# A change to a kernel

A Trainium2 kernel in raw Bass. Each change is traced through the code before it is run; then its result is given, and at the end why.

## The inputs

From the reference program:

~~~python
D_MODEL = 1024
BATCH = 1
SEQ = 256
DEPTH = 2
DEC_BATCH = 8
DEC_SEQ = 1
PAST_LEN = 1024
PAGE_SIZE = 128
BRANCH_W = D_MODEL // 2
HEAD_DIM = 64
ROPE_THETA = 500000.0
EPS = 1e-6
NEG = -1e30
FORCE = 1e9
Q_BLOCK = 128
HG_HEADS = 4
HG_K = BRANCH_W // HG_HEADS
HG_V = BRANCH_W // HG_HEADS
HG_CHUNK = 64
DSA_HEADS = BRANCH_W // HEAD_DIM
DSA_KV_HEADS = 2
IDX_HEADS = 8
IDX_DIM = 64
DSA_TOPK = 256
NSA_HEADS = BRANCH_W // HEAD_DIM
NSA_KV_HEADS = 2
CMP_BLOCK = 32
CMP_STRIDE = 16
CMP_HIDDEN = HEAD_DIM
SEL_BLOCK = 64
SEL_TOPN = 16
WINDOW = 512
DSA_KV_W = DSA_KV_HEADS * HEAD_DIM
NSA_KV_W = NSA_KV_HEADS * HEAD_DIM
IN_SPLITS = (
    HG_HEADS * HG_K, HG_HEADS * HG_K, HG_HEADS * HG_V, BRANCH_W,
    DSA_HEADS * HEAD_DIM, DSA_KV_W, DSA_KV_W, IDX_HEADS * IDX_DIM, IDX_DIM, IDX_HEADS, BRANCH_W,
    NSA_HEADS * HEAD_DIM, NSA_KV_W, NSA_KV_W, NSA_KV_W, NSA_KV_W, NSA_KV_W, NSA_KV_W, NSA_HEADS * 3, BRANCH_W,
    D_MODEL, D_MODEL, D_MODEL,
)
def setup_inputs(seed: int = 0) -> dict:
    key = jax.random.key(seed)
    ks = jax.random.split(key, 20)
    nrm = lambda k, shape, scale: scale * jax.random.normal(k, shape, jnp.float32)
    n_pages = PAST_LEN // PAGE_SIZE
    n_used = DEC_BATCH * n_pages
    n_phys = n_used + (n_used + 3) // 4
    page_table = jax.random.permutation(ks[2], n_phys)[:n_used].reshape(DEC_BATCH, n_pages).astype(jnp.int32)
    wc = min(WINDOW, PAST_LEN)
    return {
        'x_prompt': nrm(ks[0], (BATCH, SEQ, D_MODEL), 1.0),
        'x_sample': nrm(ks[1], (DEC_BATCH, DEC_SEQ, D_MODEL), 1.0),
        'cache_kv': nrm(ks[3], (DEPTH, n_phys, PAGE_SIZE, CACHE_W), 1.0),
        'page_table': page_table,
        'state_win': nrm(ks[4], (DEPTH, DEC_BATCH, wc, WIN_W), 1.0),
        'state_hgrn': nrm(ks[5], (DEPTH, DEC_BATCH, HG_HEADS, HG_K, HG_V), 0.3),
        'norm_g': 1.0 + nrm(ks[6], (DEPTH, D_MODEL), 0.02),
        'w_in': nrm(ks[7], (DEPTH, D_MODEL, IN_COLS), D_MODEL ** -0.5),
        'hgrn_lb_logits': nrm(ks[8], (DEPTH, HG_HEADS * HG_K), 0.5),
        'hgrn_onorm_g': 1.0 + nrm(ks[9], (DEPTH, HG_HEADS * HG_V), 0.02),
        'dsa_qk_norm_g': 1.0 + nrm(ks[10], (DEPTH, 2, HEAD_DIM), 0.02),
        'dsa_idx_k_norm_g': 1.0 + nrm(ks[11], (DEPTH, IDX_DIM), 0.02),
        'nsa_qk_norm_g': 1.0 + nrm(ks[12], (DEPTH, 4, HEAD_DIM), 0.02),
        'nsa_cmp_pe': nrm(ks[13], (DEPTH, 2, CMP_BLOCK, HEAD_DIM), 0.1),
        'nsa_cmp_w1': nrm(ks[14], (DEPTH, 2, CMP_BLOCK * HEAD_DIM, CMP_HIDDEN), (CMP_BLOCK * HEAD_DIM) ** -0.5),
        'nsa_cmp_b1': nrm(ks[15], (DEPTH, 2, CMP_HIDDEN), 0.01),
        'nsa_cmp_w2': nrm(ks[16], (DEPTH, 2, CMP_HIDDEN, HEAD_DIM), CMP_HIDDEN ** -0.5),
        'w_branch': nrm(ks[17], (DEPTH, 3, BRANCH_W, D_MODEL), BRANCH_W ** -0.5),
        'w_out': nrm(ks[18], (DEPTH, D_MODEL, D_MODEL), D_MODEL ** -0.5),
    }
def setup_inputs(seed=0):
    import zlib
    import numpy as np
    out = dict(_drawn_inputs(seed))
    spreads = {}
    factors = {'hgrn_onorm_g': 5.776,
     'dsa_qk_norm_g': 7.088,
     'dsa_idx_k_norm_g': 6.094,
     'nsa_qk_norm_g': 4.405,
     'nsa_cmp_pe': 5.228,
     'nsa_cmp_b1': 43.758}
    for name, (base, spread) in spreads.items():
        noise = np.random.default_rng([zlib.crc32(name.encode()), seed]).standard_normal(out[name].shape)
        drawn = base * np.exp(spread * noise) if base else spread * noise
        out[name] = jnp.asarray(drawn.astype(out[name].dtype))
    for name, factor in factors.items():
        out[name] = (out[name] * factor).astype(out[name].dtype)
    return out
~~~

## The kernel

This version passes the check below. Parts that the changes do not touch are left out, as marked.

~~~python
import numpy as np
import concourse.bass as bass
from concourse import mybir
from contextlib import ExitStack
F32 = mybir.dt.float32
I32 = mybir.dt.int32
ALU = mybir.AluOpType
ACT = mybir.ActivationFunctionType
AXX = mybir.AxisListType.X
D = 1024
LP = 256
NS = 8
# ... lines 13 to 18 left out
HD = 64
# ... lines 20 to 239 left out
def hybrid_step(nc, x_cols, pages_kv, page_table, state_win, win_k, win_v, state_hgrn, weights, small_w, cmp_w1,
                const, gate_rows, y_cols, z_keys, z_vals, p_hgrn, s_win, s_hgrn):
    ctx = ExitStack()
    with ctx:
# ... lines 244 to 320 left out
        AT = at(25472, 3, 4, 128)
# ... lines 322 to 372 left out
        lvl = K("levels").rearrange("p (l t) -> p l t", l=8).bitcast(I32)
        causal = K("causal")
        ps = ctx.enter_context(nc.psum_tensor("ps", [128, 8, 512], F32))
# ... lines 376 to 453 left out
        cosb = lambda n: K("cos").unsqueeze(1).to_broadcast([128, n, LT])
        sinb = lambda n: K("sin").unsqueeze(1).to_broadcast([128, n, LT])
        halves = (slice(0, HD), slice(HD, 128))
        HEADS = (0, 4, 1, 5, 2, 6, 3, 7)
        eight = [slice(32 * h, 32 * h + NS) for h in range(4)]
        all4 = slice(0, 96 + NS)
        quarter = [slice(32 * h, 32 * h + 32) for h in range(4)]
        seq_cols = slice(LP, LT)
# ... lines 462 to 486 left out
        def load_index_keys(engine, l, pair, pages):
            for i in range(NPG):
                for h in range(2):
                    if (2 * pair + h, i) in pages:
                        engine.dma_start(ikT[halves[h], pair, i * PAGE:(i + 1) * PAGE], page_of("index", l, pages[2 * pair + h, i]))\
# ... lines 492 to 512 left out
        def _(sp):
# ... lines 514 to 516 left out
            for l in range(DEPTH):
                l1 = bass.ds(l, 1)
                def send(name):
# ... lines 520 to 523 left out
                    if at_ >= NSLOT:
# ... lines 525 to 527 left out
                        elif old[0] == "m":
# ... lines 529 to 619 left out
        def _(pool):
# ... lines 621 to 625 left out
            for l in range(DEPTH):
# ... lines 627 to 642 left out
                for u, h2 in enumerate(halves):
                    for kv, z in enumerate((Z_NCK, Z_NCV)):
                        for g, h in enumerate(halves):
# ... lines 646 to 685 left out
        def _(pe):
# ... lines 687 to 697 left out
            for l in range(DEPTH):
                def project(name, only=None):
# ... lines 700 to 704 left out
                    for j, job in enumerate(jobs):
# ... lines 706 to 732 left out
                        elif job[0] == "S":
# ... lines 734 to 756 left out
                    last.then_inc(grp_p.sem, grp_p.mark(f"ss {name}"))
                for name in FRONT:
                    if name in SLAB_OF:
                        project(name)
                    else:
                        group(name)
                project("hf0")
                group("ss nq")
                project("hf1")
                project("hq0", 0)
                pe.wait_ge(grp_v.sem, grp_v(l, "zr nq"))
                for t in range(3):
                    n = 128 if t < 2 else NS
                    cols = slice(t * 128, t * 128 + n)
                    for i, z in enumerate((Z_DV, Z_NSV, Z_NWV)):
                        last = nc.tensor.transpose(ps[0:n, 2 + t, 128 * i:128 * i + 128], Z[:, z, cols], ident)
                last.then_inc(rows_p.sem, rows_p.mark("rows"))
                project("hq0", 1)
                pe.wait_ge(rows_a.sem, rows_a(l, "rows"))
                for t in range(2):
                    last = nc.tensor.transpose(ps[:, 2, t * NH:t * NH + NH], Z[0:NH, Z_IW, t * 128:t * 128 + 128], ident[0:NH, 0:NH])
                last.then_inc(pidx_p.sem, pidx_p.mark("iw"))
                def dots(n):
                    if n >= 2:
                        pe.wait_ge(pidx_a.sem, pidx_a(l, f"relu {n - 2}"))
                    h = HEADS[n]
                    r, j, bank = halves[h // 4], h % 4, 4 + n % 2
                    mm(ps[:, bank, 0:128], Z[r, Z_IQ + j, 0:128], Z[r, Z_IK, 0:128], start=True, stop=True)
                    mm(ps[:, bank, 128:384], Z[r, Z_IQ + j, 128:256], Z[r, Z_IK, 0:256], start=True, stop=True)\
                        .then_inc(pidx_p.sem, pidx_p.mark(f"dot {n}"))
                def key_scores(pair):
                    for i in range(2):
                        pe.wait_ge(ik_in[pair][i], (l + 1) * NPG * 16)
                    for i, h2 in enumerate(halves):
                        last = mm(ps[h2, 6, :], QI[:, pair * ROWS:(pair + 1) * ROWS], ikT[:, pair, i * 512:i * 512 + 512],
                                  start=(pair == 0), stop=(pair == 3))
                    last.then_inc(skey_p.sem, skey_p.mark(f"dot {pair}"))
                dots(0)
                dots(1)
                pe.wait_ge(sidx_v.sem, sidx_v(l, "iwd"))
                iwd = iwD.rearrange("p s h -> p (s h)")
                mm(ps[0:NS, 3, 0:64], ones[0:NS, 0:NS], iwd, start=True, stop=True)
                mm(ps[0:NS, 3, 64:128], Z[0:HD, Z_IK, seq_cols], QF[0:HD, 0, :], start=True, stop=True)
                for h2 in halves:
                    last = mm(ps[h2, 6, 0:NS], iwd, ones[0:NS, 0:NS], start=True, stop=True)
                last.then_inc(sidx_p.sem, sidx_p.mark("iwb"))
                pe.wait_ge(pidx_a.sem, pidx_a(l, "iw"))
                pe.wait_ge(sidx_a.sem, sidx_a(l, "new"))
                dots(2)
                dots(3)
                project("hq1", 0)
                dots(4)
                dots(5)
                pe.wait_ge(sidx_v.sem, sidx_v(l, "iws"))
                key_scores(0)
                dots(6)
                dots(7)
                project("hq1", 1)
                pe.wait_ge(pidx_a.sem, pidx_a(l, f"relu {NH - 1}"))
                key_scores(1)
                project("hi0")
                key_scores(2)
                project("hi1", 0)
                key_scores(3)
                project("hi1", 1)
                gates = iter(GATE_JOBS)
                mixes = iter(range(NMIX))
                def arrived(name):
                    slot, use, dmas = SLOT_AT[name]
                    pe.wait_ge(slab_in[slot], (l * SLOT_DMAS[slot] + dmas) * 16)
                    return slab_view(name)
                def mix(bank, after=None):
                    n = next(mixes)
                    if after is not None:
                        pe.wait_ge(mx_a.sem, mx_a(l, f"m {after}"))
                    a, d = n // KD, n % KD
                    v = arrived(f"m{a}{d // 2}")
                    for k in range(KD):
                        last = mm(ps[:, bank, 0:LT], v[:, k, (d % 2) * 128:(d % 2) * 128 + 128], hT[:, k, :], start=(k == 0), stop=(k == KD - 1))
                    last.then_inc(mx_p.sem, mx_p.mark(f"m {n}"))
# ... lines 837 to 842 stand in the diff
                        last = mm(ps[:, 2 + t, h * 128:h * 128 + 128], kT[:, h, t * 128:t * 128 + 128], Zq[:, h, t * 128:t * 128 + 128], start=True, stop=True)
                last.then_inc(hg_p.sem, hg_p.mark("a diag"))
                pe.wait_ge(sidx_a.sem, sidx_a(l, "relu"))
                for q in range(4):
                    h2 = halves[q // 2]
                    last = mm(ps[eight[q], 7, 0:NQ], iwS[h2], RI[h2, (q % 2) * NQ:(q % 2) * NQ + NQ], start=True, stop=True)
                last.then_inc(sidx_p.sem, sidx_p.mark("flat"))
                for i in range(8):
                    pe.wait_ge(hg_v.sem, hg_v(l, f"m {i}"))
                    b = 4 if i % 2 == 0 else 2
                    m = M_[:, i % 2, :].rearrange("p (h t) -> p h t", h=4)
                    if i < 7:
                        if i:
# ... lines 856 to 863 stand in the diff
                    last.then_inc(hg_p.sem, hg_p.mark(f"a {i}"))
                    project(*next(gates))
                project(*next(gates))
                pe.wait_ge(hg_v.sem, hg_v(l, "a 6"))
                pe.wait_ge(sidx_v.sem, sidx_v(l, "flat"))
                pe.wait_ge(hg_a.sem, hg_a(l, "far"))
                pe.wait_ge(proj_free, l * NJOB + JOB_AT["hi1", 0] + 4)
                for h in range(4):
                    c = slice(h * 128, h * 128 + 128)
                    mm(ps[:, 6, c], HV[:, 0, c], AT[:, 0, h, :], start=True, stop=True)
                    mm(ps[:, 7, c], HV[:, 0, c], AT[:, 2, h, :], start=True, stop=False)
                    last = mm(ps[:, 7, c], HV[:, 1, c], AT[:, 1, h, :], start=False, stop=True)
                last.then_inc(hg_p.sem, hg_p.mark("o"))
                project(*next(gates))
                pe.wait_ge(hg_v.sem, hg_v(l, "m 8"))
                kf = M_[:, 0, :].rearrange("p (h t) -> p h t", h=4)
                for t in range(2):
                    for h in range(4):
                        last = nc.tensor.transpose(ps[:, 2 + t, h * 128:h * 128 + 128], kf[:, h, t * 128:t * 128 + 128], ident)
                last.then_inc(hg_p.sem, hg_p.mark("kfT"))
                for h in range(4):
                    last = mm(ps[eight[h], 5, 0:128], kT[:, h, seq_cols], ident, start=True, stop=True)
                last.then_inc(hg_p.sem, hg_p.mark("kd"))
                project(*next(gates))
                pe.wait_ge(hg_a.sem, hg_a(l, "kfT"))
                kft = M_[:, 1, :].rearrange("p (t c) -> p t c", t=2)
                for h in range(4):
                    c = slice(h * 128, h * 128 + 128)
                    mm(ps[:, 4, c], kft[:, 0, c], HV[:, 0, c], start=True, stop=False)
                    last = mm(ps[:, 4, c], kft[:, 1, c], HV[:, 1, c], start=False, stop=True)
                last.then_inc(hg_p.sem, hg_p.mark("sfin"))
                for h in range(4):
                    last = mm(ps[eight[h], 2, 0:NS], Zq[:, h, seq_cols], kT[:, h, seq_cols], start=True, stop=True)
                last.then_inc(hg_p.sem, hg_p.mark("qk"))
                project(*next(gates))
                pe.wait_ge(S_in, l * 16 + 16)
                pe.wait_ge(hg_v.sem, hg_v(l, "dqk"))
                pe.wait_ge(hg_a.sem, hg_a(l, "kd"))
                for s in range(NS):
                    for h in range(4):
                        mm(ps[eight[h], 5, 128:256], FQ[:, h, s * NS:(s + 1) * NS], S[:, s, h, :], start=(s == 0), stop=False)
                for h in range(4):
                    last = mm(ps[eight[h], 5, 128:256], dqk[eight[h], :], HVs[eight[h], :], start=False, stop=True)
                last.then_inc(hg_p.sem, hg_p.mark("od"))
                def outer(i):
                    for h in range(4):
                        last = mm(ps[:, (2, 3, 6, 7)[h], :], HK[eight[h], :], VD[eight[h], 4 * i:4 * i + 4, :], start=True, stop=True)
                    last.then_inc(hg_p.sem, hg_p.mark(f"kv {i}"))
                pe.wait_ge(hg_v.sem, hg_v(l, "vd"))
                outer(0)
                pe.wait_ge(hg_a.sem, hg_a(l, "od"))
                nc.tensor.transpose(ps[:, 4, all4], od[all4], ident[all4, all4]).then_inc(hg_p.sem, hg_p.mark("odT"))
                mix(0)
                pe.wait_ge(hg_v.sem, hg_v(l, "sn 0"))
                outer(1)
                pe.wait_ge(hg_a.sem, hg_a(l, "sq"))
                for i in range(3):
                    last = mm(ps[:, (4, 5, 1)[i], 0:352], ones, HSQ[:, i * 352:(i + 1) * 352], start=True, stop=True)
                last.then_inc(hg_p.sem, hg_p.mark("ss"))
                def scores(a, t):
                    _, zq, zk = attn[a]
                    for j in range(4):
                        for g, r in enumerate(halves):
                            q = Z[r, zq + j, t * 128:t * 128 + 128]
                            if t == 0:
                                last = mm(ps[:, g, j * 128:j * 128 + 128], q, Z[r, zk, 0:128], start=True, stop=True)
                            else:
                                last = mm(ps[:, 2 + 2 * g + j // 2, (j % 2) * 256:(j % 2) * 256 + 256], q, Z[r, zk, 0:256], start=True, stop=True)
                    last.then_inc(at_p.sem, at_p.mark(f"s {a}{t}"))
                pe.wait_ge(hg_a.sem, hg_a(l, "ln ss"))
                mixed(0)
                scores(0, 0)
                pe.wait_ge(hg_v.sem, hg_v(l, "sn 1"))
                scores(0, 1)
                mix(6)
                mix(7)
                mix(6, after=1)
                for a in range(3):
                    for t in range(2):
                        for g in range(2):
# ... lines 944 to 951 left out
                    for t in range(2):
# ... lines 953 to 959 left out
                        for kb in range(t + 1):
                            for g, r in enumerate(halves):
# ... lines 962 to 981 left out
                for t in range(2):
                    for h in (0, 4, 1, 5, 2, 6, 3, 7):
                        r, j = halves[h // 4], h % 4
# ... lines 985 to 997 left out
                for t in range(2):
                    for g, r in enumerate(halves):
# ... lines 1000 to 1005 left out
                for c in range(3):
                    if c:
                        pe.wait_ge(cp_v.sem, cp_v(l, f"gb {c - 1}"))
                    for j in range(4):
                        r = slice(32 * j, 32 * j + 24)
# ... lines 1011 to 1062 left out
                for a, (h, c) in enumerate(((halves[0], 0), (halves[1], 0), (halves[0], NS))):
# ... lines 1064 to 1081 left out
                mm(ps[halves[1], 3, 0:NSEL], PTc[0:NCS, :], K("cover", NCS), start=True, stop=True).then_inc(dc_p.sem, dc_p.mark("imp"))
# ... lines 1083 to 1086 left out
                mm(ps[halves[1], 3, 0:NSEL], K("group_sum")[halves[1], :], dr[halves[1], 0:NSEL], start=True, stop=True)\
# ... lines 1088 to 1152 left out
        def _(act):
# ... lines 1154 to 1162 left out
            for l in range(DEPTH):
# ... lines 1164 to 1178 left out
                def evacuate(name, only=None):
                    for j, job in enumerate(SLAB_OF[name][2]):
# ... lines 1181 to 1194 left out
                        if name == "ikw":
                            b, i, _ = SQUARES[Z_IK]
                            for h in halves:
# ... lines 1198 to 1223 left out
                for name in FRONT[2:]:
                    if name in SLAB_OF:
                        evacuate(name)
                    elif name[:2] == "ss":
# ... lines 1228 to 1281 left out
                copy(AT[:, 2, :, :], ps[:, 6, :].rearrange("p (h t) -> p h t", h=4)).then_inc(hg_a.sem, hg_a.mark("far"))
# ... lines 1283 to 1297 left out
                silu_gates(slice(0, 2))
# ... lines 1299 to 1324 left out
                for a in range(3):
                    for t, g in GH:
# ... lines 1327 to 1329 left out
                        elif t:
# ... lines 1331 to 1340 left out
                silu_gates(slice(2, 3))
# ... lines 1342 to 1362 left out
                for g, r in enumerate(halves):
# ... lines 1364 to 1369 left out
                def shift(p):
                    act.wait_ge(pg_p.sem, pg_p(l, f"u {2 * p + 1}"))
                    lo, hi = halves
# ... lines 1373 to 1392 left out
                for th in range(2):
                    copy(SW[0:ROWS, 256 * th:256 * th + 256], ps[halves[th], 2, 0:256], SCALE)
# ... lines 1395 to 1429 left out
        def _(ve):
# ... lines 1431 to 1454 left out
            def lower_bounds():
# ... lines 1456 to 1459 left out
                TT(lbl[:, 0:DEPTH, :], logits, st[:, 0:4].unsqueeze(1).to_broadcast([128, DEPTH, 4]), ALU.subtract).then_inc(lb_v, 1)
# ... lines 1461 to 1465 left out
                TT(lbl[:, 0:DEPTH, :], lbl[:, 0:DEPTH, :], st[:, 4:8].unsqueeze(1).to_broadcast([128, DEPTH, 4]), ALU.mult)
# ... lines 1467 to 1473 left out
            for l in range(DEPTH):
# ... lines 1475 to 1507 left out
                for g, h in enumerate(halves):
                    hh = slice(4 * g, 4 * g + 4)
# ... lines 1510 to 1520 left out
                TT(iwD, Z[0:NH, Z_IW, seq_cols].unsqueeze(2).to_broadcast([NH, NS, NH]), i8.unsqueeze(1).to_broadcast([NH, NS, NH]), ALU.mult)\
                    .then_inc(sidx_v.sem, sidx_v.mark("iwd"))
                ve.memset(QI, 0.0)
                ve.drain()
                qi = QI.rearrange("p (a x) -> p a x", a=4)
                for u, h2 in enumerate(halves):
                    for g, h in enumerate(halves):
                        TC(qi[h2, :, u * NH + 4 * g:u * NH + 4 * g + 4], Z[h, Z_IQ:Z_IQ + 4, LP + u:LT:2].rearrange("p j a -> p a j"))
                ve.wait_ge(sidx_p.sem, sidx_p(l, "iwb"))
                STT(iwS, ps[:, 6, 0:NS], IW_SCALE, K("own_s"), ALU.mult, ALU.mult)
                ve.drain().then_inc(sidx_v.sem, sidx_v.mark("iws"))
                for n, h in enumerate(HEADS):
                    ve.wait_ge(pidx_a.sem, pidx_a(l, f"relu {n}"))
                    for t, c in enumerate((slice(0, 128), slice(128, 384))):
                        STT(acc[:, c], RL[:, n % 2, c], iwP[:, t, h:h + 1], causal[:, c] if n == 0 else acc[:, c], ALU.mult, ALU.add)
                    ve.drain().then_inc(pidx_v.sem, pidx_v.mark(f"acc {n}"))
                def top_keys(c):
                    for _ in range(TOPK_P // 8):
                        nc.vector.max(top8[:, :], acc[:, c])
                        ve.drain()
                        nc.vector.match_replace(acc[:, c], top8[:, :], acc[:, c], taken)
                        ve.drain()
                ve.wait_ge(sidx_a.sem, sidx_a(l, "new"))
                TT(i2, i2, iwB[0:NS, :], ALU.mult)
                ve.drain()
                TT(i2, i2, K("seq_rows", NS), ALU.mult)
                ve.drain()
                ve.memset(scores_in[0:96, NQ:NQ + 1], taken)
                RED(scores_in[eight[3], NQ:NQ + 1], i2, AXX, ALU.add)
                ve.drain().then_inc(sidx_v.sem, sidx_v.mark("new"))
                top_keys(slice(0, 128))
                ve.wait_ge(hg_a.sem, hg_a(l, "gates"))
                for h in range(4):
                    TS(kT[:, h, :], kT[:, h, :], lb1[:, h:h + 1], None, ALU.mult)
                    TS(fT[:, h, :], fT[:, h, :], lb1[:, h:h + 1], lb[:, h:h + 1], ALU.mult, ALU.add)
                ve.memset(AT[:, 0:2, :, :], 0.0)
                ve.drain().then_inc(hg_v.sem, hg_v.mark("f"))
                top_keys(slice(128, 384))
                TS(msk, acc, taken, NEG, ALU.not_equal, ALU.mult)
                ve.drain()
                TT(msk, msk, causal, ALU.add)
                ve.drain().then_inc(pidx_v.sem, pidx_v.mark("mask"))
                ve.wait_ge(hg_a.sem, hg_a(l, "ln"))
                for h in range(4):
                    nc.vector.tensor_tensor_scan(cb[:, h, :], K("chunk_reset"), D_[:, h, :], 0.0, ALU.mult, ALU.add)
                ve.drain()
                DE = (E_, D_)
                q, k = Z[:, Z_HQ:Z_HQ + 4, 0:LP], kT[:, :, 0:LP]
                tot = cb.rearrange("p h (c t) -> p h c t", c=4)[:, :, :, 63]
                def decays(i):
                    d = DE[i % 2]
                    if i <= 6:
                        w = 1 << i
                        b = cb.rearrange("p h t -> p (h t)").rearrange("p (n z w) -> p n z w", z=2, w=w)
                        o = d.rearrange("p h t -> p (h t)").rearrange("p (n z w) -> p n z w", z=2, w=w)
                        mid = b[:, :, 0, w - 1:w].to_broadcast([128, 1024 // (2 * w), w])
                        TT(o[:, :, 0, :], mid, b[:, :, 0, :], ALU.subtract)
                        if i < 6:
                            TT(o[:, :, 1, :], b[:, :, 1, :], mid, ALU.subtract)
                        else:
                            TC(o[:, :, 1, :], b[:, :, 1, :])
                    else:
                        b = cb.rearrange("p h (c t) -> p h c t", c=4)
                        o = d.rearrange("p h (c t) -> p h c t", c=4)
                        T = lambda c: tot[:, :, c:c + 1].to_broadcast([128, 4, 64])
                        m = 4 if i == 8 else 2
                        TT(o[:, :, 0:m, :], tot[:, :, 0:m].unsqueeze(3).to_broadcast([128, 4, m, 64]), b[:, :, 0:m, :], ALU.subtract)
                        if i == 7:
                            TC(o[:, :, 2, :], b[:, :, 2, :])
                            TT(o[:, :, 3, :], b[:, :, 3, :], T(2), ALU.add)
                            ve.drain()
                            TT(o[:, :, 0, :], o[:, :, 0, :], T(1), ALU.add)
                        else:
                            TT(st[:, 0:4], tot[:, :, 3], tot[:, :, 2], ALU.add)
                            ve.drain()
                            TT(st[:, 4:8], st[:, 0:4], tot[:, :, 1], ALU.add)
                            TT(o[:, :, 2, :], o[:, :, 2, :], T(3), ALU.add)
                            TT(o[:, :, 1, :], o[:, :, 1, :], st[:, 0:4].unsqueeze(2).to_broadcast([128, 4, 64]), ALU.add)
                            ve.drain()
                            TT(o[:, :, 0, :], o[:, :, 0, :], st[:, 4:8].unsqueeze(2).to_broadcast([128, 4, 64]), ALU.add)
                    ve.drain().then_inc(hg_v.sem, hg_v.mark(f"d {i}"))
# ... lines 1602 to 1610 stand in the diff
                        x = unsorted if n else scores_in
                        nc.vector.max(sorted_[all4, 8 * n:8 * n + 8], x[all4])
                        ve.drain()
                        if n < TOPK_S // 8 - 1:
                            nc.vector.match_replace(unsorted[all4], sorted_[all4, 8 * n:8 * n + 8], x[all4], taken)
                            ve.drain()
                def best_of_pairs():
                    for a in (0, 2):
                        TC(pairs_[eight[a]], sorted_[eight[a + 1]])
                    ve.drain()
                    for a, best in ((0, ALU.max), (2, ALU.min)):
                        STT(sorted_[eight[a]], pairs_[eight[a]], -1.0, sorted_[eight[a]], ALU.mult, best)
                    ve.drain()
                def sort_pairs():
                    r, x, o = slice(0, 64 + NS), sorted_, pairs_
                    d = NQ // 2
                    while d:
                        xs, os = (v[r].rearrange("p (n z d) -> p n z d", z=2, d=d) for v in (x, o))
                        TT(os[:, :, 0, :], xs[:, :, 0, :], xs[:, :, 1, :], ALU.max)
                        TT(os[:, :, 1, :], xs[:, :, 0, :], xs[:, :, 1, :], ALU.min)
                        ve.drain()
                        x, o, d = o, x, d // 2
                def threshold():
                    one = eight[0]
                    TC(pairs_[one], sorted_[eight[2]])
                    for q in (1, 2):
                        ve.memset(scores_in[quarter[q], NQ:NQ + 1], -taken)
                    ve.drain()
                    STT(pairs_[one], pairs_[one], -1.0, sorted_[one], ALU.mult, ALU.max)
                    ve.drain()
                    RED(tkv[one, 0:1], pairs_[one], AXX, ALU.min)
                    ve.drain()
                    for q in range(1, 4):
                        TC(tkv[eight[q], 0:1], tkv[one, 0:1])
                    ve.drain()
                def compared(step):
                    if step == 0:
                        TS(dropped[all4], scores_in[all4], sgn[all4], tkv[all4, 0:1], ALU.mult, ALU.is_lt)
                    if step == 1:
                        TS(equal[all4], scores_in[all4], sgn[all4], tkv[all4, 0:1], ALU.mult, ALU.is_equal)
                    if step == 2:
                        ve.drain()
                        RED(tkv[all4, 2:3], dropped[all4], AXX, ALU.add)
                    if step == 3:
                        ve.drain()
                        RED(tkv[all4, 3:4], equal[all4], AXX, ALU.add)
                def limits(step):
                    one, counts = eight[0], tkv[0:NS, 4:12].rearrange("p (k q) -> p q k", q=4)
                    ve.drain()
                    if step == 0:
                        for q in range(4):
                            TC(counts[:, q, :], tkv[eight[q], 2:4])
                    if step == 1:
                        RED(tkv[one, 1:2], tkv[one, 4:12], AXX, ALU.add)
                    if step == 2:
                        TS(tkv[one, 1:2], tkv[one, 1:2], float(TOPK_S - 4 * (NQ + 1)), None, ALU.add)
                    if 3 <= step <= 5:
                        q = step - 2
                        TT(tkv[one, 3 + q:4 + q], tkv[one, q if q == 1 else 2 + q:q + 1 if q == 1 else 3 + q], tkv[one, 7 + q:8 + q], ALU.subtract)
                    if step == 6:
                        for q in range(1, 4):
                            TC(tkv[eight[q], 1:2], tkv[one, 3 + q:4 + q])
                def dropped_ties(step):
                    ve.drain()
                    if step == 0:
                        nc.vector.tensor_tensor_scan(rank[all4], ones[all4, 0:1].to_broadcast([96 + NS, NQ + 1]), equal[all4], 0.0, ALU.mult, ALU.add)
                    if step == 1:
                        STT(equal[all4], rank[all4], tkv[all4, 1:2], equal[all4], ALU.is_gt, ALU.mult)
                    if step == 2:
                        TT(dropped[all4], dropped[all4], equal[all4], ALU.add)
                        ve.drain().then_inc(sidx_v.sem, sidx_v.mark("left out"))
                decays(0)
                for i in range(9):
                    if i < 8:
                        decays(i + 1)
                    if 2 <= i <= 5:
                        left_out([i - 2])
                    ve.wait_ge(hg_a.sem, hg_a(l, f"e {i}"))
                    m = M_[:, i % 2, :].rearrange("p (h t) -> p h t", h=4)
                    if i == 8:
# ... lines 1691 to 1702 left out
                    elif i <= 7:
# ... lines 1704 to 1708 left out
                TT(VD[all4], HVs[all4].unsqueeze(1).to_broadcast([96 + NS, NS, 128]),
                   K("own_32")[all4].unsqueeze(2).to_broadcast([96 + NS, NS, 128]), ALU.mult).then_inc(hg_v.sem, hg_v.mark("vd"))
# ... lines 1711 to 1734 left out
                def out_of_psum(a, t):
                    ve.wait_ge(at_p.sem, at_p(l, f"o {a}{t}"))
                    o, c = ps[:, 6 + t, :].rearrange("p (j t) -> p j t", j=4), slice(t * 128, t * 128 + 128)
                    last = TT(Y[:, 1, :, c], o, Y[:, 1, :, c], ALU.mult) if a == 0 else TC(OC[:, a, :, c], o)
                    last.then_inc(at_v.sem, at_v.mark(f"ev {a}{t}"))
                def normalised(a):
                    for t, g in GH:
# ... lines 1742 to 1746 left out
                        TT(x, x, st[:, 16 + c:20 + c].unsqueeze(2).to_broadcast([128, 4, n]), ALU.mult)
# ... lines 1748 to 1773 left out
                for t in range(2):
                    for g in range(2):
                        STT(SC[:, t, 4 * g:4 * g + 4], ps[:, 4 + 2 * g + t, 0:4 * NCP].rearrange("p (h c) -> p h c", h=4), SCALE,
                            K("cmp_add")[:, t * NCP:(t + 1) * NCP].unsqueeze(1).to_broadcast([128, 4, NCP]), ALU.mult, ALU.add)
# ... lines 1778 to 1781 left out
                TT(scb, scb, st[:, 0:16].unsqueeze(2).to_broadcast([128, 16, NCP]), ALU.subtract).then_inc(cp_v.sem, cp_v.mark("s"))
# ... lines 1783 to 1787 left out
                TT(scb, scb, st[:, 32:48].unsqueeze(2).to_broadcast([128, 16, NCP]), ALU.mult)
                ve.drain()
                TT(SC, SC, K("cmp_mul").rearrange("p (t c) -> p t c", t=2).unsqueeze(2).to_broadcast([128, 2, NH, NCP]), ALU.mult)\
# ... lines 1791 to 1799 left out
                for g, r in enumerate(halves):
# ... lines 1801 to 1815 left out
                def join(p):
                    ve.wait_ge(dc_a.sem, dc_a(l, f"hb {p}"))
                    x = ps[:, 6 + p % 2, :].rearrange("p (x n g) -> p x n g", x=4, g=2)
                    lo, hi = halves
# ... lines 1820 to 1862 left out
                lo = halves[1]
# ... lines 1864 to 1880 left out
                STT(x, dr[lo, 0:NSEL - 1].unsqueeze(2).to_broadcast([ROWS, NSEL - 1, SB]), NEG, x, ALU.mult, ALU.add)
# ... lines 1882 to 1904 left out
                for gg, r in enumerate(halves):
# ... lines 1906 to 1988 left out
~~~

## The check

Each version is built for the chip and then run in the instruction-level simulator with its race detector on. The run must end, and the outputs must be finite and agree with the reference within bounds. A version can fail by a data race, a semaphore race, a deadlock, NaN or inf, wrong values, a read of memory that it has not written, or a refusal by the build. The simulator fills memory that was never written with NaN and refuses most reads of bytes that still belong to an earlier tile. The race detector takes semaphore waits and drains, with what follows from them, as order. Queue order serves between TensorE's matmuls and transposes, except in the row-tile case below; on another engine it does not order a compute instruction's write after an earlier compute instruction's read, whatever the distance. It also counts as data races, when nothing orders them, two engines on one PSUM bank and 32-partition quadrant, reads included; two matmuls from different row tiles of one tiling mode into one bank and quadrant; and two Pool instructions in which different Q7 cores both read or both write the same 16 partitions, the cores being counted from each operand's start partition. A wait on an engine's compute instruction covers its earlier compute instructions. Most reads of SBUF or PSUM bytes last written under another tensor's name are refused, padding included.

## Change 1, to the kernel above

~~~diff
--- before.py
+++ after.py
@@ -837,6 +837,12 @@
                 def mixed(n):
                     pe.wait_ge(mx_a.sem, mx_a(l, f"m {n}"))
                 Zq = Z[:, Z_HQ:Z_HQ + 4, :]
+                def level_blocks(i):
+                    if i < 5:
+                        return [(h, h) for h in halves]
+                    if i == 5:
+                        return [(slice(r, r + 32), slice(r + 32, r + 64)) for r in (0, 64)]
+                    return [(halves[0], halves[1])]
                 pe.wait_ge(hg_v.sem, hg_v(l, "f"))
                 for t in range(2):
                     for h in range(4):
@@ -856,8 +862,10 @@
                             pe.wait_ge(hg_v.sem, hg_v(l, f"a {i - 2}" if i >= 2 else "a diag"))
                         for t in range(2):
                             for h in range(4):
-                                x = m[:, h, t * 128:t * 128 + 128]
-                                last = mm(ps[:, b + t, h * 128:h * 128 + 128], x, x, start=True, stop=True)
+                                for s, q in level_blocks(i):
+                                    x = m[:, h, t * 128 + s.start:t * 128 + s.stop]
+                                    y = m[:, h, t * 128 + q.start:t * 128 + q.stop]
+                                    last = mm(ps[s, b + t, h * 128 + q.start:h * 128 + q.stop], x, y, start=True, stop=True)
                     else:
                         for h in range(4):
                             last = mm(ps[:, 6, h * 128:h * 128 + 128], m[:, h, 0:128], m[:, h, 128:256], start=True, stop=True)
@@ -1602,9 +1610,17 @@
                 def merge(i, banks, level):
                     ve.wait_ge(hg_p.sem, hg_p(l, "a diag" if i < 0 else f"a {i}"))
                     rest()
+                    if i < 0:
+                        areas = [(slice(0, 128), slice(0, 128))]
+                    elif i < 6:
+                        areas = [(h, h) for h in halves]
+                    else:
+                        areas = [halves]
                     for t in range(2):
-                        nc.vector.copy_predicated(AT[:, t, :, :], lvl[:, level:level + 1, :].to_broadcast([128, 4, 128]),
-                                                  ps[:, banks + t, :].rearrange("p (h t) -> p h t", h=4))
+                        for s, q in areas:
+                            w = q.stop - q.start
+                            nc.vector.copy_predicated(AT[s, t, :, q], lvl[s, level:level + 1, q].to_broadcast([s.stop - s.start, 4, w]),
+                                                      ps[s, banks + t, :].rearrange("p (h t) -> p h t", h=4)[:, :, q])
                     ve.drain().then_inc(hg_v.sem, hg_v.mark("a diag" if i < 0 else f"a {i}"))
                 def left_out(rounds):
                     for n in rounds:
~~~

### Trace

1. Hunks in order.
   - TensorE, new `level_blocks(i)`: a pure Python list of (partition slice, column slice). It touches no buffer or semaphore.
   - TensorE, levels `i < 7`: each 128x128 product per (t, h) becomes two 64x64 (i 0 to 4), two 32x32 (i = 5) or one 64x64 (i = 6). It reads `M_[:, i % 2]` and writes banks `b + t`, with b = 4 or 2. `hg_p` is still raised once per level.
   - VectorE, `merge`: the masked copy from `ps[:, banks + t]` into `AT[:, t]` is cut into `areas`. The semaphore names stay the same.

2. Blocks by hand.
   - For i = 0, `[(h, h) for h in halves]` gives (0:64, 0:64) and (64:128, 64:128). At t = 0, h = 0 the calls are `ps[0:64, 4, 0:64]` from x = m[:, 0, 0:64] and the same y, then `ps[64:128, 4, 64:128]` from m[:, 0, 64:128].
   - At t = 1, h = 3 the second block reads m[:, 3, 192:256] and writes `ps[64:128, 5, 448:512]`, ending exactly at the bank's edge of 512.
   - For i = 5 the pairs are (0:32, 32:64) and (64:96, 96:128). At h = 1, t = 0 the writes are `ps[0:32, 2, 160:192]` and `ps[64:96, 2, 224:256]`.
   - For i = 6 the write is `ps[0:64, 4 + t, h*128+64 : h*128+128]`.
   - lhsT has as many columns as the output has partitions (64, 32, 64), and rhs has the output's column count. All shapes agree.

3. Is each product the one its level needs? In `decays(i)` the time axis is viewed as (n, z, w) with w = 1 << i. The z = 0 half gets mid minus b, the z = 1 half gets b minus mid.
   - So keys sit in the first half of each 2w block and queries in the second. `AT` is the moving operand under `HV[:, 0, c]`, so its partition is the key and its column the query.
   - For i = 0 to 4, 2w is 2 to 32, so every pair lies inside one diagonal 64x64 block.
   - For i = 5, w = 32: keys 0:32 with queries 32:64, and 64:96 with 96:128, exactly the two blocks.
   - For i = 6, w = 64: keys 0:64, queries 64:128. The single block is complete.
   No needed pair is dropped by the matmuls.

4. Do the areas of `merge` cover the same pairs? For i < 0 the area is 128x128, as before. For 0 to 5 it is the two diagonal 64x64 blocks, which hold all pairs of those levels. For i = 6, `[halves]` is a list with one tuple, so `s, q` unpack to 0:64 and 64:128, the needed block.
   - The mask data and the callers' `level` argument are in left-out lines. Even if a mask at a lower level marked entries of a higher one, the later merge at that level overwrites them inside its own area.
   - The block with keys 64:128 and queries 0:64 is non-causal and stays at the zero of `ve.memset(AT[:, 0:2, :, :], 0.0)`, unless the full diagonal merge writes it, which is unchanged.

5. At i = 5, does `merge` read PSUM that nothing wrote? It reads `ps[0:64, 2 + t]`, columns 0:64 of each head, while level 5 wrote only partitions 0:32, columns 32:64. The rest is from level 3, which wrote the whole 64x64 block into banks 2 and 3 (odd i gives b = 2).
   - The same holds for partitions 64:128, columns 64:128. So all bytes have been written, under the same tensor `ps`.
   - `start=True` clears written-bits on the bank's touched quadrants, not data. The Trainium skill, under PSUM, says unwritten bytes of the region keep their old data and remain readable.
   - Those old values fall outside the level-5 pairs, so the predicate keeps `AT` there. The values are finite level-3 products in any case.
   Levels 0 to 4 and 6 read exactly what the same level wrote.

6. Do the bit clears harm an open group? Every call has `start=True, stop=True`, so nothing accumulates. The second block clears other quadrants, and each head's block clears bits of finished heads only, whose data remains.

7. PSUM order.
   - Level 1 writes banks 2 and 3 after `hg_v` "a diag". Level 2 writes 4 and 5 after "a 0". Level 5 waits for "a 3". Level 6 waits for "a 4".
   - Each of those marks comes from `ve.drain().then_inc(...)` after all the area copies, so the copies of the earlier merge are finished.
   - On the other side, `merge` waits on `hg_p` "a i", attached to `last`, the final block of t = 1, h = 3. Matmuls complete in program order, so all sixteen are covered (eight at level 6).
   - Stale quadrants read at level 5 were written by level 3, ordered by the same wait. Their next printed writer is the `kfT` transposes, past `pe.wait_ge(hg_v.sem, hg_v(l, "a 6"))`.
   The gate projections' banks are left out, but the areas read and written are subsets of the former ones.

8. Could the two blocks collide inside TensorE? Both contract over all 128 partitions of `M_`, so there is one row tile. Their outputs start at partitions 0 and 64, different column tiles, which may share a bank. Starts 0 and 64 with M of 64 or 32 are legal tile positions. Against differently tiled neighbours, such as `project`, queue order on TensorE applies, since no second row tile appears in these products.

9. Are the new VectorE operands legal? For s = 64:128, `AT[s, t, :, q]` is [64, 4, 64], `lvl[s, level:level+1, q]` is [64, 1, 64] broadcast to [64, 4, 64], and the PSUM view, sliced `[:, :, q]`, is [64, 4, 64]. All three start at partition 64. At i = 6 all start at 0, with column offset 64. There is one PSUM input, 4-byte elements, and SBUF operands in one quadrant, so the two-quadrant hang has no A instruction here.

10. Do VectorE neighbours conflict? Within one `merge` the copies write disjoint parts of `AT`: different partitions, or different t. The `ve.drain()` that ends each merge separates it from the next one, which up to level 5 touches the same `AT` cells. The mask is constant. `M_` is not touched by this function.

11. Does a name get clobbered? In `merge`, `s`, `q`, `w` are local, so VectorE's outer `q, k` views survive for the left-out product lines. In TensorE, `s`, `q` and `y` are plain loop names. Printed later uses (`for s in range(NS)`, q inside `scores`) assign their own. `h` in the comprehensions has its own scope, so the head loop is intact.

12. `M_` reuse: levels read the slot i % 2 as before, and the final block's increment still follows every read of it. The number of marks is unchanged, so later counts and waits do not shift.

13. Weighing. No fault was found in shapes, order, marks or coverage. The riskiest new access is the level-5 merge reading PSUM cells outside the two 32x32 outputs. It is closed by level 3's full 64x64 writes into the same banks 2 and 3 and by the retained data under `start=True`. What remains uncertain is the left-out mask table and `mm` helper. The forecast is that this version passes.

Verdict before the run: it passes the check (chance of passing: 92 in 100).

### Result

The version passed the check. It also gave the right result on a Trainium2 chip.

## Why change 1 passed

A near version read memory that it had not written, or went out of bounds:

~~~text
RuntimeError: Attempt to read data for psum tensor ps (id: 1) accessed memory that's partially uninitialized
~~~

From that version to this one:

~~~diff
--- before.py
+++ after.py
@@ -1611,7 +1611,15 @@
                     ve.wait_ge(hg_p.sem, hg_p(l, "a diag" if i < 0 else f"a {i}"))
                     rest()
+                    if i < 0:
+                        areas = [(slice(0, 128), slice(0, 128))]
+                    elif i < 6:
+                        areas = [(h, h) for h in halves]
+                    else:
+                        areas = [halves]
                     for t in range(2):
-                        nc.vector.copy_predicated(AT[:, t, :, :], lvl[:, level:level + 1, :].to_broadcast([128, 4, 128]),
-                                                  ps[:, banks + t, :].rearrange("p (h t) -> p h t", h=4))
+                        for s, q in areas:
+                            w = q.stop - q.start
+                            nc.vector.copy_predicated(AT[s, t, :, q], lvl[s, level:level + 1, q].to_broadcast([s.stop - s.start, 4, w]),
+                                                      ps[s, banks + t, :].rearrange("p (h t) -> p h t", h=4)[:, :, q])
                     ve.drain().then_inc(hg_v.sem, hg_v.mark("a diag" if i < 0 else f"a {i}"))
                 def left_out(rounds):
~~~

It could most easily have broken at the masked copy. The matmuls now write only 64x64 or 32x32 blocks, and a copy over `ps[:, banks + t, :]` would still read all 128 partitions and 512 columns, masked cells included. The new `areas` prevents that. For i from 0 to 4 and for i = 6, the copy reads exactly what that level's matmuls wrote.

At i = 5 it reads two 64x64 blocks where only `(slice(r, r + 32), slice(r + 32, r + 64))` is fresh. The rest was written by level 3 in banks 2 and 3, and in full by "a diag" before that. The PSUM page says `first_mm` clears bits, not data.

The near version has the old full-width `copy_predicated`, and its message is a read of `ps` that is "partially uninitialized". That the simulator checks masked-off source elements too follows from this message. The message names no bank. Likely it is level 0's merge from banks 4 and 5, where the printed `dots` fill only columns 0:384, leaving head 3's off-diagonal cells unwritten if no left-out line wrote them.

Coverage holds too: pairs of levels 0 to 4 lie within 32-wide blocks, level 5 needs the two 32x32 blocks, and level 6 keys 0:64 with queries 64:128.

The trace in hindsight. Step 5 decided it, with steps 3 and 4 for coverage: "Levels 0 to 4 and 6 read exactly what the same level wrote".

Step 3 is false at i = 6: "the z = 1 half gets b minus mid"; there the code runs `TC(o[:, :, 1, :], b[:, :, 1, :])`.

Step 6 is false in "clears bits of finished heads only": a start clears the whole bank in its quadrants, so head 0's also clears those of heads 1 to 3, not yet written at that level. No data is lost.

Step 10's claim that `M_` "is not touched by this function" rests on `rest()`, which is left out. Steps 4 and 13 left the mask table and `mm` open. The pass shows that they serve this version.

To carry over. When matmuls are narrowed to part of a PSUM tile, compare every later read with the written cells level by level, masked-off elements of a predicated copy included. Where a read is wider than its level's write, find the earlier write that filled the rest.
